# A change to a kernel

A Trainium2 kernel in Tile. Each change is traced through the code before it is run; then its result is given, and at the end why.

## The inputs

From the reference program:

~~~python
D_MODEL = 1024
BATCH = 1
SEQ = 1024
DEPTH = 2
CTX_LEN = 256
GRID_W = 64
Q_BLOCK = 128
ROPE_THETA = 10000.0
NORM_EPS = 1e-6
N_MIXERS = 2
GQA_HEADS = 16
GQA_KV_HEADS = 4
GQA_GROUP = GQA_HEADS // GQA_KV_HEADS
GQA_HEAD_DIM = 64
GQA_WIDTH = GQA_HEADS * GQA_HEAD_DIM
GQA_KV_WIDTH = GQA_KV_HEADS * GQA_HEAD_DIM
GQA_IN_COLS = 2 * GQA_KV_WIDTH + 2 * GQA_WIDTH
GQA_CTX_COLS = 2 * GQA_KV_WIDTH
MLA_HEADS = 16
MLA_NOPE = 64
MLA_ROPE = 32
MLA_V = 64
MLA_Q_LORA = 384
MLA_KV_LORA = 256
MLA_WIDTH = MLA_HEADS * MLA_V
MLA_CTX_COLS = MLA_KV_LORA + MLA_ROPE
MLA_IN_COLS = MLA_CTX_COLS + MLA_Q_LORA + MLA_WIDTH
kernel_name = "hybrid_gqa_mla_diffusion_block"
_drawn_inputs = setup_inputs
def setup_inputs(seed: int = 0) -> dict:
    key = jax.random.key(seed)
    ks = jax.random.split(key, 24)
    D = D_MODEL
    return {
        "x": _normal(ks[0], (BATCH, SEQ, D), 1.0),
        "c": _normal(ks[1], (BATCH, D), 1.0),
        "ctx": _normal(ks[2], (BATCH, CTX_LEN, D), 1.0),
        "c_ctx": _normal(ks[3], (D,), 1.0),
        "l0_w_mod": _normal(ks[4], (D, 3 * D), 0.5 * D ** -0.5),
        "l0_b_mod": _normal(ks[5], (3 * D,), 0.01),
        "l0_norm": _gain(ks[6], D),
        "l0_w_in": _normal(ks[7], (D, GQA_IN_COLS), D ** -0.5),
        "l0_q_norm": _gain(ks[8], GQA_HEAD_DIM),
        "l0_k_norm": _gain(ks[9], GQA_HEAD_DIM),
        "l0_w_out": _normal(ks[10], (GQA_WIDTH, D), GQA_WIDTH ** -0.5),
        "l1_w_mod": _normal(ks[11], (D, 3 * D), 0.5 * D ** -0.5),
        "l1_b_mod": _normal(ks[12], (3 * D,), 0.01),
        "l1_norm": _gain(ks[13], D),
        "l1_w_in": _normal(ks[14], (D, MLA_IN_COLS), D ** -0.5),
        "l1_kv_a_norm": _gain(ks[15], MLA_KV_LORA),
        "l1_w_kv_b": _normal(ks[16], (MLA_KV_LORA, MLA_HEADS * (MLA_NOPE + MLA_V)), MLA_KV_LORA ** -0.5),
        "l1_q_a_norm": _gain(ks[17], MLA_Q_LORA),
        "l1_w_q_b": _normal(ks[18], (MLA_Q_LORA, MLA_HEADS * (MLA_NOPE + MLA_ROPE)), MLA_Q_LORA ** -0.5),
        "l1_q_norm": _gain(ks[19], MLA_NOPE + MLA_ROPE),
        "l1_k_nope_norm": _gain(ks[20], MLA_NOPE),
        "l1_k_rope_norm": _gain(ks[21], MLA_ROPE),
        "l1_w_out": _normal(ks[22], (MLA_WIDTH, D), MLA_WIDTH ** -0.5),
    }
def setup_inputs(seed=0):
    import zlib
    import numpy as np
    out = dict(_drawn_inputs(seed))
    spreads = {}
    factors = {'ctx': 8.0,
     'c_ctx': 3.369,
     'l0_b_mod': 8.0,
     'l0_norm': 8.0,
     'l0_q_norm': 8.0,
     'l0_k_norm': 8.0,
     'l1_b_mod': 8.0,
     'l1_norm': 8.0,
     'l1_kv_a_norm': 8.0,
     'l1_q_a_norm': 8.0,
     'l1_w_q_b': 4.025,
     'l1_q_norm': 8.0,
     'l1_k_nope_norm': 8.0,
     'l1_k_rope_norm': 21.726}
    for name, (base, spread) in spreads.items():
        noise = np.random.default_rng([zlib.crc32(name.encode()), seed]).standard_normal(out[name].shape)
        drawn = base * np.exp(spread * noise) if base else spread * noise
        out[name] = __import__('jax').numpy.asarray(drawn.astype(out[name].dtype))
    for name, factor in factors.items():
        out[name] = (out[name] * factor).astype(out[name].dtype)
    return out
~~~

## The kernel

This version passes the check below. Parts that the changes do not touch are left out, as marked.

~~~python
from contextlib import ExitStack
import numpy as np
import concourse.bass as bass
import concourse.tile as tile
from concourse import mybir
from concourse.masks import make_identity
from concourse._compat import with_exitstack
F32 = mybir.dt.float32
F32R = mybir.dt.float32r
BF16 = mybir.dt.bfloat16
AF = mybir.ActivationFunctionType
ALU = mybir.AluOpType
AX = mybir.AxisListType
PSUM = bass.MemoryType.PSUM
DRAM = bass.MemoryType.DRAM
P = 128
D = 1024
KT = D // P
NL = 1024
NC = 256
NT = NL + NC
TL = NL // P
TT = NT // P
# ... lines 24 to 27 left out
def hybrid_kernel(ctx: ExitStack, tc: tile.TileContext, ins: dict, out: bass.AP):
# ... lines 29 to 35 left out
    rawp = ctx.enter_context(tc.tile_pool(name="raw", bufs=3))
# ... lines 37 to 46 left out
    x1d = dram.tile([NT, D], F32, name="x1d")
    gated = [dram.tile([2, D], F32, name=f"gated{i}") for i in range(2)]
# ... lines 49 to 59 left out
    vd = [dram.tile([n, TT, P, 256], F32, name=f"vd{n}") for n in (1, 4)]
    sgd = [dram.tile([8, P, NT], F32, name="sgd0"), dram.tile([8, P, NL], F32, name="sgd1")]
    od = [dram.tile([8, P, NT], F32, name="od0"), dram.tile([8, P, NL], F32, name="od1")]
    def in_order(engine):
        return tc.manual_schedule(engines={engine})
# ... lines 65 to 67 left out
    def mm3(ps, lh, ll, rh, rl, ks, first=True, last=True, between=None):
        ks = list(ks)
        for i, k in enumerate(ks):
            pe.matmul(ps, lhsT=lh(k), rhs=rh(k), start=first and i == 0, stop=False)
# ... lines 72 to 75 left out
    def staged(items, *stages):
        items = list(items)
        held = {}
        for t in range(len(items) + len(stages) - 1):
            for j, stage in enumerate(stages):
# ... lines 81 to 85 left out
    def rstd_of(small, ss, n, tag):
        w = ss.shape[-1]
        ms = small.tile([P, w], F32, name=tag + "_ms", tag=tag + "_ms")
        dve.tensor_scalar(ms, ss, 1.0 / n, EPS, op0=ALU.mult, op1=ALU.add)
# ... lines 90 to 101 left out
    def load_weight(w, kt, c0, cols, share=2, slot=None, todo=None):
# ... lines 103 to 108 left out
        for k in range(0, kt, step):
            for c in range(0, cols, wid):
                n = min(step, kt - k)
                def piece(k=k, n=n, c=c):
                    r = rawp.tile([P, 1024], F32, name="wraw", tag="wraw")
                    rv = r[:, : n * wid].rearrange("p (k n) -> p k n", n=wid)
                    ks, cs = slice(k, k + n), slice(c, c + wid)
# ... lines 116 to 128 left out
    A = [const.tile([P, KT, 2], F32, name=f"A{i}") for i in range(2)]
    Bv = [const.tile([P, KT, 2], F32, name=f"B{i}") for i in range(2)]
    class ModPart:
# ... lines 132 to 135 left out
        def load(self, k, m=1):
            c0 = self.sec * D + self.part * self.n
# ... lines 138 to 150 left out
        def end(self):
            l, sec, st, n = self.l, self.sec, self.st, self.n
            cs = slice(self.part * n, self.part * n + n)
            if sec == 2:
                brow = self.rowp.tile([P, 512], F32, name="modbrow", tag="w512")[:2, :n]
                for r in range(2):
                    sp.dma_start(brow[r:r + 1, :],
                                 ins[f"l{l}_b_mod"][2 * D + cs.start:2 * D + cs.stop].rearrange("(o n) -> o n", o=1))
                pg = self.ps_tp.tile([P, 512], F32, name="tp", tag="tp")[:2, :n]
                pe.matmul(pg, lhsT=fold, rhs=st["row"], start=True, stop=True)
                dve.tensor_add(brow, pg, brow)
                sp.dma_start(gated[l][:, cs], brow)
                return
            t = self.ps_tp.tile([P, 512], F32, name="tp", tag="tp")
            nk = n // P
            for k in range(nk):
                pe.matmul(t[:, 2 * k:2 * k + 2], lhsT=st["row"][:, k * P:(k + 1) * P], rhs=fold, start=True, stop=True)
            tv = t[:, :2 * nk].rearrange("p (k j) -> p k j", j=2)
            k0 = nk * self.part
            ks = slice(k0, k0 + nk)
            bias = colsT[:, l, 8 * sec + k0:8 * sec + k0 + nk].unsqueeze(2).broadcast_to([P, nk, 2])
            if sec == 0:
                dve.tensor_tensor(Bv[l][:, ks, :], tv, bias, op=ALU.add)
            else:
                nw = colsT[:, l, 24 + k0:24 + k0 + nk].unsqueeze(2).broadcast_to([P, nk, 2])
                s1 = const.tile([P, 4, 2], F32, name="mods1", tag="mods1")[:, :nk, :]
                dve.tensor_tensor(s1, tv, bias, op=ALU.add)
                dve.scalar_tensor_tensor(A[l][:, ks, :], s1, 1.0, nw, op0=ALU.add, op1=ALU.mult)
    class Plan:
# ... lines 180 to 183 left out
        def run(self):
            engines = mybir.EngineType
            with tc.manual_schedule(engines={engines.PE, engines.Activation, engines.DVE, engines.Pool, engines.SP}):
                for _, _, fn, args in sorted(self.todo, key=lambda e: e[:2]):
                    fn(*args)
    def norm_rows(xt, small):
        junk = small.tile([P, D], BF16, name="junk", tag="junk", bufs=1)
        ss = small.tile([P, 1], F32, name="xss", tag="xss")
        act.activation(junk, xt, AF.Square, accum_out=ss)
        rs = rstd_of(small, ss, D, "x")
        dve.tensor_scalar(xt, xt, rs, None, op0=ALU.mult)
    def modulate(l, pair, xs, hT, ps_tp, tmpp, share=2, k2s=range(KT // 2)):
        cond = 1 if pair == 4 else 0
        hh, hl = hT[cond]
        cs = slice(0, 256) if cond else slice(pair * 256, pair * 256 + 256)
        for k2 in k2s:
# ... lines 200 to 205 left out
            for kk in range(2):
                k = 2 * k2 + kk
                dve.tensor_scalar(h[:, kk * 256:(kk + 1) * 256], t[:, kk * 256:(kk + 1) * 256],
                                  A[l][:, k, cond:cond + 1], Bv[l][:, k, cond:cond + 1], op0=ALU.mult, op1=ALU.add)
# ... lines 210 to 213 left out
    def h_cols(hT, tt):
        hh, hl = hT[0 if tt < TL else 1]
        cs = slice((tt % TL) * P, (tt % TL + 1) * P)
        return (lambda k: hh[:, k, cs]), (lambda k: hl[:, k, cs])
    def alloc_hT(st, name, n):
# ... lines 219 to 221 left out
        return tiles.tile([P, KT, n], F32R, name="hh"), tiles.tile([P, KT, n], F32R, name="hl")
    def gate_slice(l, c, m, s0, n, w, hT, ps_mm, wk):
        hh, hl = hT[0 if s0 < NL else 1]
        hs = slice(s0 % NL, s0 % NL + n)
        ms = slice(m * P, (m + 1) * P)
        ps = ps_mm.tile([P, 512], F32, name="mm", tag="mm")
        mm3(ps[:, :n], lambda k: w[0][:, k, ms], lambda k: w[1][:, k, ms],
            lambda k: hh[:, k, hs], lambda k: hl[:, k, hs], range(KT))
        th = wk.tile([P, 512], F32, name="gth", tag="w512")
        act.activation(th[:, :n], ps[:, :n], AF.Tanh, scale=0.5)
        dve.scalar_tensor_tensor(th[:, :n], th[:, :n], 1.0, ps[:, :n], op0=ALU.add, op1=ALU.mult)
        sp.dma_start(sgd[l][4 * c + m, :, s0:s0 + n], th[:, :n])
    class Attention:
# ... lines 235 to 265 left out
        def load_v(self, u):
            key, w = u["vg"], self.ops["vw"]
            if key not in self.vcache:
                v = self.vp.tile([P, TT, w], F32, name="v", tag="v")
# ... lines 270 to 321 left out
        def do_scores(self, u, kt, p, between):
# ... lines 323 to 325 left out
            for j, (lh, rf) in enumerate(prods):
# ... lines 327 to 332 left out
        def pair_sum(self, p2):
            t = self.ap.tile([P, 1024], F32, name="acd", tag="acd", bufs=2)
            for n in range(2):
                ns = slice(n * 512, n * 512 + 512)
# ... lines 337 to 371 left out
        def finish(self, u):
# ... lines 373 to 377 left out
            def parts(dst):
                if lat:
                    r = slice(64 * u["par"], 64 * u["par"] + 64)
                    return [(slice(64 * n, 64 * n + 64), dst[u["pair"], r, 512 * n:512 * n + 512], lambda t: t)
                            for n in range(2)]
                g = u["g"]
                return [(slice(0, P), dst[2 * g:2 * g + 2, :, NL:].rearrange("a p n -> p a n"),
# ... lines 385 to 388 left out
            def total():
                t = s["av"]
                for i, part in enumerate(s["total"]):
# ... lines 392 to 398 left out
                self.later((4, spread), (6, scale), (9, store))
            def spread():
                nonlocal rb, sg
                rb = op.tile([P, 512], F32, name="rb", tag="rb", bufs=1)
                sg = op.tile([P, 512], F32, name="sg", tag="sg", bufs=1)
                for rows, src, view in parts(sgd[l]):
                    sp.dma_start(view(sg[rows, :]), src)
                for n in range(2):
                    sp.dma_start(rb[64 * n:64 * n + 64, :], rrow[n:n + 1, :].broadcast_to([64, 512]))
            def scale():
                pool.tensor_mul(rb, rb, sg)
                pool.tensor_mul(o, o, rb)
            def store():
                for rows, dst, view in parts(od[l]):
                    sp.dma_start(dst, view(o[rows, :]))
            self.totals.append(total)
        def run_turns(self):
            while self.turns:
                self.turns.pop(0)()
        def run(self, lead, ahead, extra, tail):
            count = lead
            parts = None
            with tc.manual_schedule(engines={mybir.EngineType.PE, mybir.EngineType.DVE, mybir.EngineType.Activation}):
                for t, u in enumerate(self.units):
                    kts = u["kts"]
                    for v in self.units[t:t + 2]:
                        self.load_v(v)
                    while self.started < min(t + 1 + ahead, len(self.units)):
                        self.start_unit()
                    whole = len(kts) > 4
                    cut = 6 if u is self.last_lat else 0
                    def one_more():
                        nonlocal count
                        count += 1
                        self.maxima(count, t + 1 + ahead)
                    for group in (kts[:cut], kts[cut:]):
                        if not group:
                            continue
                        end = group[-1] == kts[-1]
                        final = t == len(self.units) - 1 and end
                        p2s = [self.pp.tile([P, 2, 1024], F32, name="p", tag="p", bufs=5) for _ in range(len(group) // 2)]
                        ps = [p2[:, a, :] for p2 in p2s for a in range(2)]
                        late = not whole and t >= len(self.units) - 2
                        n1 = len(ps) - (4 if whole and end else 2 if late else 0)
                        for i, kt in enumerate(group):
                            self.run_deferred(self.step)
                            self.do_scores(u, kt, ps[i], one_more)
                            self.step += 1
                            if i < n1:
                                self.add_up(u, [ps[i]], [])
                        if final:
                            tail()
                        self.run_turns()
                        if late or final:
                            self.add_up(u, [], ps[n1:])
                        elif n1 < len(ps):
                            sums = [self.pair_sum(p2) for p2 in p2s[n1 // 2:]]
                            self.add_up(u, *(([], sums) if cut else (sums, [])))
                        if final:
                            self.run_deferred(self.step + 2)
                        while self.totals:
                            self.totals.pop(0)()
                        if t % 2 and end:
                            if parts:
                                parts()
                            parts = extra.pop(0)() if extra else None
                        self.do_av(u, group, ps)
                        self.step += (2 + len(group)) // 3
                while self.totals:
                    self.totals.pop(0)()
            self.run_deferred(self.step)
        def flush(self):
            self.run_deferred(1 << 30)
    def fetch_o(l, tt, r, ks):
        cs = slice(tt * P, (tt + 1) * P)
        sp.dma_start(r.rearrange("p (k n) -> p k n", n=P)[:, ks, :], od[l][ks, :, cs].rearrange("k p n -> p k n"))
    def fetch_first(l, n):
        rs = [rawp.tile([P, D], F32, name="oraw", tag="wraw") for _ in range(n)]
        for tt, r in enumerate(rs):
            fetch_o(l, tt, r, slice(0, KT - 1))
# ... lines 479 to 491 stand in the diff
                gb[cond] = gp.tile([P, D], F32, name="gb", tag="gb")
                sp.dma_start(gb[cond], gated[l][cond:cond + 1, :].broadcast_to([P, D]))
            sp.dma_start(t[2], resid(tt))
        def split_o(t, r, ks):
            oh, ol = t[:2]
            rv = r.rearrange("p (k n) -> p k n", n=P)[:, ks, :]
            act.copy(oh[:, ks, :], rv)
            dve.tensor_sub(ol[:, ks, :], rv, raw(oh[:, ks, :]))
        def mult(t, ks, first, last, halves=(0, 1)):
            oh, ol, xt, ys = t
            for n in halves:
                wh, wl = ws[n]
                mm3(ys[n], lambda k: oh[:, k, :], lambda k: ol[:, k, :],
                    lambda k: wh[:, k, :], lambda k: wl[:, k, :], ks, first, last)
        def add(tt, t):
            oh, ol, xt, ys = t
            cond = 0 if tt < TL else 1
            for n in range(2):
                ns = slice(n * 512, (n + 1) * 512)
                yt = op.tile([P, 512], F32, name="yt", tag="yt", bufs=2)
                dve.tensor_mul(yt, ys[n], gb[cond][:, ns])
                (dve if n else pool).tensor_add(xt[:, ns], xt[:, ns], yt)
                if tt == nt - 1 and by_half:
                    sink(tt, xt, ns)
# ... lines 516 to 547 stand in the diff
    w_in0 = ins["l0_w_in"]
    st0 = ExitStack()
    stP = ExitStack()
    ps_mm = stP.enter_context(tc.tile_pool(name="psmm0", bufs=4, space=PSUM, reuse_waits="tile"))
    stT = ExitStack()
    ps_tp = stT.enter_context(tc.tile_pool(name="pstp0", bufs=3, space=PSUM, reuse_waits="tile"))
    ps_mod = stT.enter_context(tc.tile_pool(name="psmod0", bufs=1, space=PSUM, reuse_waits="tile"))
    right = dict(side="right", reuse_waits="tile")
    lat = st0.enter_context(tc.tile_pool(name="hlat0", bufs=1, reuse_waits="tile"))
    pad(lat, 96)
    hT = [(lat.tile([P, KT, NL], F32R, name="hh"), lat.tile([P, KT, NL], F32R, name="hl")), None]
    s32 = stT.enter_context(tc.tile_pool(name="conds", bufs=1, **right)).tile([P, KT, 32], F32, name="s32")
    pool.memset(s32, 0.0)
    stR, stM, stX = ExitStack(), ExitStack(), ExitStack()
    small = stR.enter_context(tc.tile_pool(name="sml0", bufs=3, **right))
    wk = stR.enter_context(tc.tile_pool(name="wk0", bufs=6, **right))
    tab = stR.enter_context(tc.tile_pool(name="tab0", bufs=1, **right))
    sg2 = []
    xp = stX.enter_context(tc.tile_pool(name="xp0", bufs=4, **right))
    mp = [stM.enter_context(tc.tile_pool(name="modw", bufs=1, reuse_waits="tile"))]
    plan = Plan()
    def cond_load():
        rows = wk.tile([P, 512], F32, name="condrows", tag="w512")[:16, :P]
        act.dma_start(rows[0:8, :], ins["c"][0].rearrange("(a p) -> a p", p=P))
        act.dma_start(rows[8:16, :], ins["c_ctx"].rearrange("(a p) -> a p", p=P))
        return rows
    def cols_load():
        rows = wk.tile([P, 512], F32, name="colrows", tag="w512")[:64, :P]
        for l in range(2):
            act.dma_start(rows[32 * l:32 * l + 24, :], ins[f"l{l}_b_mod"].rearrange("(a p) -> a p", p=P))
            act.dma_start(rows[32 * l + 24:32 * l + 32, :], ins[f"l{l}_norm"].rearrange("(a p) -> a p", p=P))
        return rows
    def cond_setup(rows):
        dve.reduce_sum(fold, ident.rearrange("p (j i) -> p i j", j=4)[:, 0:2, :], axis=AX.X)
        t = ps_tp.tile([P, 512], F32, name="tp", tag="tp")[:, :16]
        pe.transpose(t, rows, ident[:16, :16])
        th = const.tile([P, 16], F32, name="condth")
        act.activation(th, t, AF.Tanh, scale=0.5)
        u = const.tile([P, 16], F32, name="condu")
        dve.scalar_tensor_tensor(u, th, 1.0, t, op0=ALU.add, op1=ALU.mult)
        dve.tensor_scalar(s32[:, :, 0:2], u.rearrange("p (j k) -> p k j", k=KT), 0.5, None, op0=ALU.mult)
    def cols_setup(rows):
        t = ps_tp.tile([P, 512], F32, name="tp", tag="tp")[:, :64]
        pe.transpose(t, rows, ident[:64, :64])
        dve.tensor_copy(colsT, t.rearrange("p (l j) -> p l j", l=2))
    xs = {}
    def x_load(tt):
        if tt in (4, 5):
            xs[tt] = mp[0].tile([P, 4, 256], F32, name="mraw", tag="mraw", bufs=4).rearrange("p k n -> p (k n)")
        else:
            xs[tt] = xp.tile([P, D], F32, name="xt", tag="xt")
        sp.dma_start(xs[tt], x_in[tt * P:(tt + 1) * P, :] if tt < TL else ctx_in[(tt - TL) * P:(tt - TL + 1) * P, :])
    def x_norm(tt, t, steps=(0, 1.0, 1.7)):
        st = {}
        def squares():
            junk = small.tile([P, D], BF16, name="junk", tag="junk", bufs=1)
            st["ss"] = small.tile([P, 1], F32, name="xss", tag="xss")
            act.activation(junk, xs[tt], AF.Square, accum_out=st["ss"])
        def root():
            st["rs"] = rstd_of(small, st["ss"], D, "x")
        def scale():
            dve.tensor_scalar(xs[tt], xs[tt], st["rs"], None, op0=ALU.mult)
        for d, fn in zip(steps, (squares, root, scale)):
            plan.at(t + d, fn)
    def mod_group(pair, g, t, ts, on_act, low, d=0.45):
        cond = 1 if pair == 4 else 0
        cs = slice(0, 256) if cond else slice(pair * 256, pair * 256 + 256)
        st = {}
        def turn():
            st["t"] = ps_tp.tile([P, 512], F32, name="tp", tag="tp")
            for kk in range(2):
                for j in range(2):
                    k = 2 * g + kk
                    pe.transpose(st["t"][:, kk * 256 + j * P: kk * 256 + (j + 1) * P],
                                 xs[2 * pair + j][:, k * P:(k + 1) * P], ident)
        def scale():
            st["h"] = wk.tile([P, 512], F32, name="hmod", tag="w512")
            for kk in range(2):
                k = 2 * g + kk
                dst, src = (v[:, kk * 256:(kk + 1) * 256] for v in (st["h"], st["t"]))
# ... lines 628 to 630 left out
                else:
                    dve.tensor_scalar(dst, src, a, b, op0=ALU.mult, op1=ALU.add)
# ... lines 633 to 643 left out
    def tab_alloc():
        for nm in ("k", "q"):
            t = tab.tile([P, 2, TL, 64], F32, name=f"rope_{nm}")
# ... lines 647 to 649 left out
    def tab_load():
        sp.dma_start(tabs["q"][3], ins["rope0"].rearrange("p (a t d) -> p a t d", a=2, t=TL))
    def tab_cos(nm):
        cw, _, w, _ = tabs[nm]
        pool.tensor_mul(cw, tabs["q"][0], w.unsqueeze(1).broadcast_to([P, TL, 64]))
    def tab_sin(nm):
        _, sw, w, _ = tabs[nm]
        for h in range(2):
            for s_ in range(2):
                o_ = h * 32 + s_ * 16
                i_ = h * 32 + (1 - s_) * 16
                pool.tensor_mul(sw[:, :, o_:o_ + 16], tabs["q"][1][:, :, o_:o_ + 16],
                                w[:, i_:i_ + 16].unsqueeze(1).broadcast_to([P, TL, 16]))
    ws = {}
    def weight(nm, c0, begin, loads, splits, shares=(2, 2, 2, 2)):
        pieces, held = [], []
        def alloc():
            ws[nm] = load_weight(w_in0, KT, c0, 512, 2, todo=pieces)
# ... lines 668 to 672 left out
    def products(nm, tt, i):
        if i == 0:
            acc[nm, tt] = ps_mm.tile([P, 512], F32, name="mm", tag="mm")
# ... lines 676 to 678 left out
    def finish_tile(nm, tt, e, nh, tabset, dst_h, dst_l, pair0, late=0):
# ... lines 680 to 690 left out
        def gains():
# ... lines 692 to 699 left out
            if tt < TL:
# ... lines 701 to 714 left out
        cs = slice(tt * P, (tt + 1) * P)
# ... lines 716 to 741 left out
    def gate_tile(c, m, s0, slot):
        n = min(512, NT - s0)
        hs = slice(s0 % NL, s0 % NL + n)
        ms = slice(m * P, (m + 1) * P)
        step = 2 * 512 // n
        st = {}
        def part(k0):
            if k0 == 0:
                st["ps"] = ps_mm.tile([P, 512], F32, name="mm", tag="mm")
            hh, hl = hT[0 if s0 < NL else 1]
            w = ws[f"g{c}"]
            mm3(st["ps"][:, :n], lambda k: w[0][:, k, ms], lambda k: w[1][:, k, ms],
                lambda k: hh[:, k, hs], lambda k: hl[:, k, hs], range(k0, k0 + step), k0 == 0, k0 + step == KT)
# ... lines 755 to 757 left out
        def times():
            th = st["th"]
            dve.scalar_tensor_tensor(th[:, :n], th[:, :n], 1.0, st["ps"][:, :n], op0=ALU.add, op1=ALU.mult)
        def store():
            sp.dma_start(sgd[0][4 * c + m, :, s0:s0 + n], st["th"][:, :n])
        for i in range(KT // step):
            plan.at(slot + i, part, i * step)
        e = slot + KT // step
# ... lines 766 to 782 left out
    def mod_rows(sec, q, t, rows, end, second=0.05):
# ... lines 784 to 787 left out
        plan.at(us(end), m.end)
    plan.at(us(0), lambda: rows.update(cond=cond_load(), cols=cols_load()))
    mod_load(0, 0, 0.1)
    for tt in range(2):
# ... lines 792 to 826 left out
    for g, times in enumerate(((18.6, 21.27, 23.95, 25.5), (27.6, 29.2, 30.8, 32.3), (34.5, 36.7, 38.3, 39.8),
                               (41.2, 42.6, 44.0, 45.4))):
        for tt in range(4):
            plan.at(us(times[tt]), products, "kv", tt, g)
    def context_room():
        stM.close()
        cxt = st0.enter_context(tc.tile_pool(name="hctx0", bufs=1, reuse_waits="tile"))
        hT[1] = (cxt.tile([P, KT, NC], F32R, name="hhc"), cxt.tile([P, KT, NC], F32R, name="hlc"))
# ... lines 835 to 839 left out
    for tt in (4, 5):
# ... lines 841 to 844 left out
    for tt in (6, 7):
# ... lines 846 to 851 left out
    for tt in (8, 9):
        plan.at(15.7, x_load, tt)
        x_norm(tt, 30 + 3 * (tt - 8), (0, 1, 3))
    for tt in range(4):
        kv_tile(tt, (12.6, 13.8, 15.4, 17.7)[tt])
    slot = 16
    for tts in (range(6), range(6, TT)):
        for tt in tts:
# ... lines 860 to 869 left out
        for tt in tts:
# ... lines 871 to 873 left out
    for tt in range(TT):
# ... lines 875 to 882 left out
    for l, sec in ((0, 2), (1, 0), (1, 1), (1, 2)):
        for half in range(2):
            mh = ModPart(l, sec, half, 512, lambda: mp[0], 8, wk, ps_mod, ps_tp)
            for k in range(KT):
# ... lines 887 to 890 left out
            plan.at(at_step + 12.1, mh.end)
# ... lines 892 to 899 left out
    def l0_load(u, at):
        kp = at.kp
        g = u["g"]
        r = slice(64 * (g % 2), 64 * (g % 2) + 64)
# ... lines 904 to 916 left out
        if lat:
            h = u["h"]
            r = slice(64 * (h % 2), 64 * (h % 2) + 64)
# ... lines 920 to 922 left out
        else:
            for par in range(2):
                r = slice(64 * par, 64 * par + 64)
                cs = slice(512 * par, 512 * par + 512)
# ... lines 927 to 932 left out
    def l0_scores(s, kt):
        ks = slice(kt * P, (kt + 1) * P)
# ... lines 935 to 937 left out
    for g in range(4):
        of_g = []
        for j in range(2):
            for par in range(2):
                of_g.append(dict(kind="lat", g=g, h=4 * g + 2 * j + par, pair=2 * g + j, par=par,
                                 vg=(0, 0), vc=64 * g, kts=list(range(TT))))
        units += of_g
    ctxu = [dict(kind="ctx", g=g, vg=(0, 0), vc=64 * g, kts=[8, 9]) for g in range(4)]
    for g, pos in ((0, 4), (1, 9), (3, 18), (2, 19)):
        units.insert(pos, ctxu[g])
    at = Attention(0, units, dict(scale=0.125, load=l0_load, scores=l0_scores, kbufs=2, qbufs=3, vw=256))
    stE = ExitStack()
    with tc.tile_pool(name="wkg0a", bufs=4, **right) as wkg:
        for m in range(2, 4):
            for s0 in range(0, NT, 512):
                gate_slice(0, 0, m, s0, min(512, NT - s0), ws["g0"], hT, ps_mm, wkg)
    at.open_early(stE)
    at.start_unit()
    pieces = []
    wo = [load_weight(ins["l0_w_out"], KT, 0, 512, 0, todo=pieces)]
    with tc.tile_pool(name="wkg0b", bufs=2, **right) as wkg:
        for m in range(4):
            for s0 in range(0, NT, 512):
                gate_slice(0, 1, m, s0, min(512, NT - s0), ws["g1"], hT, ps_mm, wkg)
                if m or s0 == 1024:
                    at.maxima(at.done + 4, 2)
                at.step += 1
                at.run_turns()
                if s0 == 512:
                    pieces.pop(0)()()
    stP.close()
    st0.close()
    wo.append(load_weight(ins["l0_w_out"], KT, 512, 512, 0, todo=pieces))
    stL, stLP = ExitStack(), ExitStack()
    at.open_late(stL, stLP)
    first = []
    at.run(28, 3, pieces, lambda: first.extend(fetch_first(0, 2)))
    stLP.close()
    stE.close()
    w_in1 = ins["l1_w_in"]
    stl, stc, stP = ExitStack(), ExitStack(), ExitStack()
    stT = ExitStack()
    rpsum = dict(space=PSUM, reuse_waits="tile")
    ps_mm = stP.enter_context(tc.tile_pool(name="psmm1", bufs=4, **rpsum))
    ps_tp = stT.enter_context(tc.tile_pool(name="pstp1", bufs=4, **rpsum))
    stQ, stK = ExitStack(), ExitStack()
    qtab = stQ.enter_context(tc.tile_pool(name="tab1b", bufs=1, **right))
    xcp = stK.enter_context(tc.tile_pool(name="xc1", bufs=2, **right))
    gains1 = qtab.tile([P, 768], F32, name="gains1")
    rope1 = qtab.tile([P, 2 * TL * 32 + 1], F32, name="rope1")
    pad(qtab, 220)
    def tables1():
        sp.dma_start(gains1, ins["gains1"].broadcast_to([P, 768]))
        sp.dma_start(rope1, ins["rope1"])
    with ExitStack() as st:
        xp = st.enter_context(tc.tile_pool(name="xpp0", bufs=3, **right))
        gp = st.enter_context(tc.tile_pool(name="gp0", bufs=1, **right))
        wk = st.enter_context(tc.tile_pool(name="wk1a", bufs=2, **right))
        small = st.enter_context(tc.tile_pool(name="sml1a", bufs=3, **right))
        pad(small, 224)
        stO = ExitStack()
        op = stO.enter_context(tc.tile_pool(name="opp0", bufs=3, **right))
        hold = []
        hT1 = []
        def flush(upto):
            while len(hold) >= upto and hold:
                pair, xs = hold.pop(0)
                modulate(1, pair, xs, hT1, ps_tp, wk)
        xs_of = {}
        def sink0(tt, xt):
            if tt < TL:
                sp.dma_start(x1d[tt * P:(tt + 1) * P, :], xt)
            norm_rows(xt, small)
            xs_of.setdefault(tt // 2, []).append(xt)
            if tt == 3:
                tables1()
            if tt % 2 == 0:
                flush(1)
            elif tt < TL:
                hold.append((tt // 2, xs_of[tt // 2]))
        def started0():
            at.flush()
            stL.close()
# ... lines 1021 to 1027 stand in the diff
    def proj1(tt, w, cols):
        ps = ps_mm.tile([P, 512], F32, name="mm", tag="mm")
        lh, ll = h_cols(hT, tt)
        mm3(ps[:, :cols], lh, ll, lambda k: w[0][:, k, :], lambda k: w[1][:, k, :], range(KT))
        return ps
    w_qa, w_q, w_kva, w_kr = (gains1[:, a:b] for a, b in ((0, 384), (384, 480), (480, 736), (736, 768)))
    cosB, sinB = (rope1[:, a * TL * 32:(a + 1) * TL * 32].rearrange("p (t d) -> p t d", t=TL) for a in range(2))
    w_kn = rope1[:, 2 * TL * 32:]
    done_q = {}
    with ExitStack() as st:
        wk = st.enter_context(tc.tile_pool(name="wk1b", bufs=3, **right))
        sg2 = st.enter_context(tc.tile_pool(name="stg1a", bufs=2, **right))
        latp = st.enter_context(tc.tile_pool(name="latp1a", bufs=3, **right))
        small = st.enter_context(tc.tile_pool(name="sml1b", bufs=3, **right))
        plan = Plan()
        def weight1(slot, w, kt, c0, cols, order, begin, splits, share=2):
            pieces, held = [], {}
            def alloc():
                slot.extend(load_weight(w, kt, c0, cols, share, todo=pieces))
            plan.at(begin, alloc)
            for n, i in enumerate(order):
                plan.at(begin + 0.01 * n, lambda i=i: held.update({i: pieces[i]()}))
                plan.at(splits[n], lambda i=i: held[i]())
        wkvr, wkvb, wqa = [], [], []
        weight1(wkvr, w_in1, KT, 0, 288, range(3), -20, (-5, -4, -3))
        weight1(wkvb, ins["l1_w_kv_b"], 2, 0, 2048, (0, 2, 1, 3), -2.9, (1.5, 5, 8.7, 10.35), 1)
        def group(k2):
            modulate(1, 4, xs_of[4], hT, ps_tp, wk, 2, (k2,))
        for k2, b in enumerate((25.5, 35.5, 45.5, 55.5)):
            plan.at(b, group, k2)
        def compress(tt, b):
            st = {}
            def mult():
                st["ps"] = proj1(tt, wkvr, 288)
            def squares():
                ps = st["ps"]
                st["ss"] = ss = small.tile([P, 2], F32, name="kvss", tag="kvss")
                sq = wk.tile([P, 512], F32, name="sq", tag="w512")
                act.activation(sq[:, :256], ps[:, :256], AF.Square, accum_out=ss[:, 0:1])
                act.activation(sq[:, 256:288], ps[:, 256:288], AF.Square, accum_out=ss[:, 1:2])
            def power():
                ss = st["ss"]
                ms = small.tile([P, 2], F32, name="kvms", tag="kvms")
                dve.tensor_scalar(ms[:, 0:1], ss[:, 0:1], 1.0 / 256, EPS, op0=ALU.mult, op1=ALU.add)
                dve.tensor_scalar(ms[:, 1:2], ss[:, 1:2], 1.0 / 32, EPS, op0=ALU.mult, op1=ALU.add)
                st["rs"] = small.tile([P, 2], F32, name="kvrs", tag="kvrs")
                pool.tensor_tensor(st["rs"], ms, mhalf[:, :2], op=ALU.pow)
            def gains():
                ps, rs = st["ps"], st["rs"]
                st["kn"] = kn = wk.tile([P, 288], F32, name="kvn", tag="kvn", bufs=2)
                dve.scalar_tensor_tensor(kn[:, 256:288], ps[:, 256:288], rs[:, 1:2], w_kr, op0=ALU.mult, op1=ALU.mult)
                dve.scalar_tensor_tensor(kn[:, :256], ps[:, :256], rs[:, 0:1], w_kva, op0=ALU.mult, op1=ALU.mult)
                if tt < TL:
                    r_ = kn[:, 256:288]
                    t2 = small.tile([P, 2, 2, 8], F32, name="krt2", tag="krt2")
                    rv = r_.rearrange("p (a s d) -> p a s d", a=2, s=2)
                    sv = sinB[:, tt, :].rearrange("p (a s d) -> p a s d", a=2, s=2)
                    for s_ in range(2):
                        pool.tensor_mul(t2[:, :, s_, :], rv[:, :, 1 - s_, :], sv[:, :, s_, :])
                    t3 = small.tile([P, 32], F32, name="krt3", tag="krt3")
                    pool.tensor_mul(t3, r_, cosB[:, tt, :])
                    pool.tensor_add(r_, t3, t2.rearrange("p a s d -> p (a s d)"))
            plan.at(b, mult)
            plan.at(b + 3.3, squares)
            plan.at(b + 4.4, power)
            plan.at(b + 5.2, gains)
            return st
        def latent(tt, st, b):
            cs = slice(tt * P, (tt + 1) * P)
            def turn():
                kn = st["kn"]
                st["tp"] = tp = ps_tp.tile([P, 512], F32, name="tp", tag="tp")
                for j in range(2):
                    pe.transpose(tp[:, j * P:(j + 1) * P], kn[:, j * P:(j + 1) * P], ident)
                pe.transpose(tp[:32, 256:384], kn[:, 256:288], ident)
            def parts():
                tp = st["tp"]
                st["kvh"] = latp.tile([P, 2, P], F32R, name="kvh", tag="lat_h")
                st["kvl"] = latp.tile([P, 2, P], F32R, name="kvl", tag="lat_l")
                split(st["kvh"], st["kvl"], tp[:, :256].rearrange("p (a n) -> p a n", a=2))
# ... lines 1108 to 1114 left out
        def expand(tt, st, g2, b):
            hs = slice(8 * g2, 8 * g2 + 8)
            g = st[g2] = {}
            def mult(c):
                kvh, kvl = st["kvh"], st["kvl"]
                wh, wl = (w.rearrange("p k (h c d) -> p k h c d", c=2, d=64) for w in wkvb)
                g[c] = ps_mm.tile([P, 512], F32, name="mmkv"[:3 + c], tag="mm")
# ... lines 1122 to 1144 left out
        def store(tt, st, g2, b):
            cs = slice(tt * P, (tt + 1) * P)
# ... lines 1147 to 1162 left out
        for p_ in range(TT + 3):
            b = (0, 3.3, 6.6)[p_] if p_ < 3 else 10 * p_ - 12
            if p_ < TT:
                sts[p_] = compress(p_, b)
            if 0 <= p_ - 1 < TT:
                latent(p_ - 1, sts[p_ - 1], (9.9, 11.2)[p_ - 1] if p_ < 3 else b + 3.3)
            for g2 in range(2):
                if 0 <= p_ - 2 < TT:
                    expand(p_ - 2, sts[p_ - 2], g2, b + (5 if p_ < 3 else 3.7) + 3.2 * g2)
                if 0 <= p_ - 3 < TT:
                    store(p_ - 3, sts[p_ - 3], g2, b + 6.4 + 3.2 * g2)
        def q_first(tt, b):
# ... lines 1175 to 1183 left out
            def gains():
                done_q[tt] = qn = rawp.tile([P, 1024], F32, name="qan", tag="wraw")[:, :384]
# ... lines 1186 to 1190 left out
        weight1(wqa, w_in1, KT, 288, 384, range(4), 81.3, (82.5, 85.2, 88.5, 91.5))
# ... lines 1192 to 1195 left out
    def l1_load(u, at):
        qp, kp = at.qp, at.kp
        h = u["h"]
        r = slice(64 * (h % 2), 64 * (h % 2) + 64)
# ... lines 1200 to 1211 left out
    def l1_scores(s, kt):
        ks = slice(kt * P, (kt + 1) * P)
# ... lines 1214 to 1217 left out
    for p_ in range(8):
        for par in range(2):
            h = 2 * p_ + par
            units.append(dict(kind="lat", h=h, pair=p_, par=par, vg=(h // 4, 128 * (h // 2 % 2)), vc=64 * par,
                              kts=list(range(TT))))
# ... lines 1223 to 1225 left out
    with ExitStack() as st:
# ... lines 1227 to 1232 left out
        cwq = tab.tile([P, TL, 96], F32, name="cwq")
        swq = tab.tile([P, TL, 32], F32, name="swq")
        dve.tensor_copy(cwq[:, :, 0:64], w_q[:, 0:64].unsqueeze(1).broadcast_to([P, TL, 64]))
        pool.tensor_mul(cwq[:, :, 64:96], cosB, w_q[:, 64:96].unsqueeze(1).broadcast_to([P, TL, 32]))
        for h in range(2):
            for s_ in range(2):
                o_ = h * 16 + s_ * 8
                i_ = h * 16 + (1 - s_) * 8
                pool.tensor_mul(swq[:, :, o_:o_ + 8], sinB[:, :, o_:o_ + 8],
                                w_q[:, 64 + i_:64 + i_ + 8].unsqueeze(1).broadcast_to([P, TL, 8]))
# ... lines 1243 to 1253 left out
        def q_latent(tt, qn):
            cs = slice(tt * P, (tt + 1) * P)
# ... lines 1256 to 1264 left out
        def q_fetch(tt, _):
            cs = slice(tt * P, (tt + 1) * P)
# ... lines 1267 to 1271 left out
        def q_expand(tt, c, w, lat):
            qah, qal = lat
            held = []
            for q4 in range(2):
                ns = slice(384 * q4, 384 * q4 + 384)
                ps = ps_mm.tile([P, 512], F32, name="mm", tag="mm")
# ... lines 1278 to 1298 left out
        def q_store(tt, c, held):
            cs = slice(tt * P, (tt + 1) * P)
# ... lines 1301 to 1312 left out
        wg = load_weight(w_in1, KT, 672, 512)
# ... lines 1314 to 1318 left out
        def gate(plan):
            def fn(tt, held):
                for _ in range(plan[tt]):
                    gate_slice(1, 0, *todo_g.pop(0), 512, wg, hT, ps_mm, wk)
# ... lines 1323 to 1325 left out
        staged(range(TL), q_compress, q_latent, later, expand(0), gate((0, 0, 0, 0, 0, 1, 1, 1)), later, store(0))
        wqb.append(load_weight(ins["l1_w_q_b"], 3, 768, 768))
        wg1 = load_weight(w_in1, KT, 1184, 512)
        staged(range(TL), q_fetch, expand(1), gate((0, 1, 0, 1, 0, 1, 1, 1)), store(1))
# ... lines 1330 to 1333 left out
    wo = [load_weight(ins["l1_w_out"], KT, 0, 512, 0, todo=pieces)]
    with tc.tile_pool(name="wkg1", bufs=4, **right) as wkg:
        at.start_unit()
        for c, m, s0 in [(0, *v) for v in todo_g] + [(1, *v) for v in slices]:
            gate_slice(1, c, m, s0, 512, (wg, wg1)[c], hT, ps_mm, wkg)
# ... lines 1339 to 1346 left out
    wo.append(load_weight(ins["l1_w_out"], KT, 512, 512, 0, todo=pieces))
    stL, stLP = ExitStack(), ExitStack()
    at.open_late(stL, stLP)
    first = []
    at.run(28, 2, pieces, lambda: first.extend(fetch_first(1, 3)))
    stLP.close()
    stE.close()
    with ExitStack() as st:
        op = st.enter_context(tc.tile_pool(name="opp1", bufs=4, **right))
        xp = st.enter_context(tc.tile_pool(name="xpp1", bufs=3, **right))
        gp = st.enter_context(tc.tile_pool(name="gp1", bufs=1, **right))
        ps_y = st.enter_context(tc.tile_pool(name="psy1", bufs=6, **rpsum))
        def sink1(tt, xt, ns=slice(0, D)):
            sp.dma_start(out[0, tt * P:(tt + 1) * P, ns], xt[:, ns])
# ... lines 1361 to 1363 left out
        out_proj(1, wo, lambda tt: x1d[tt * P:(tt + 1) * P, :], sink1, TL, op, lambda tt: xp, gp, ps_y, first, started1, True)
# ... lines 1365 to 1367 left out
def _rope(rot_dim):
# ... lines 1369 to 1377 left out
    return np.ascontiguousarray(t.reshape(2, TL, P, rot_dim).transpose(2, 0, 1, 3).reshape(P, -1))
def kernel(**inputs):
# ... lines 1380 to 1384 left out
    for i, d in enumerate((64, 32)):
# ... lines 1386 to 1391 left out
    out = nc.dram_tensor("out_0", (1, NL, D), F32, kind="ExternalOutput").ap()
# ... lines 1393 to 1396 left out
~~~

## The check

Each version is built for the chip and then run in the instruction-level simulator with its race detector on. The run must end, and the outputs must be finite and agree with the reference within bounds. A version can fail by a data race, a semaphore race, a deadlock, NaN or inf, wrong values, a read of memory that it has not written, or a refusal by the build. The simulator fills memory that was never written with NaN and refuses most reads of bytes that still belong to an earlier tile. Tile gives a tile its slot at its first write; tiles of one tag take their slots in the order in which the code first writes them, while other ready work may be reordered; a deadlock over slots is found when the kernel is built. The race detector takes semaphore waits and drains, with what follows from them, as order. Queue order serves between TensorE's matmuls and transposes, except in the row-tile case below; on another engine it does not order a compute instruction's write after an earlier compute instruction's read, whatever the distance. It also counts as data races, when nothing orders them, two engines on one PSUM bank and 32-partition quadrant, reads included; two matmuls from different row tiles of one tiling mode into one bank and quadrant; and two Pool instructions in which different Q7 cores both read or both write the same 16 partitions, the cores being counted from each operand's start partition. A wait on an engine's compute instruction covers its earlier compute instructions. Most reads of SBUF or PSUM bytes last written under another tensor's name are refused, padding included.

## Change 1, to the kernel above

~~~diff
--- before.py
+++ after.py
@@ -479,13 +479,22 @@
         return rs
     def out_proj(l, ws, resid, sink, nt, op, xp, gp, ps_y, first, started, by_half):
         gb = {}
-        together = len(first)
+        together, ahead = len(first), not l
         def load(tt):
             oh = op.tile([P, KT, P], F32R, name="oh", tag="oh")
             ol = op.tile([P, KT, P], F32R, name="ol", tag="ol")
-            xt = xp(tt).tile([P, D], F32, name="xt", tag="xt")
+            xt = None if ahead else xp(tt).tile([P, D], F32, name="xt", tag="xt")
             ys = [ps_y.tile([P, 512], F32, name="y", tag="mm") for _ in range(2)]
-            return oh, ol, xt, ys
+            return [oh, ol, xt, ys]
+        raws = {}
+        def fetch(tt):
+            if tt < nt:
+                raws[tt] = rawp.tile([P, D], F32, name="oraw", tag="wraw")
+                fetch_o(l, tt, raws[tt], slice(0, KT))
+        xts = {}
+        def x_begin(tt):
+            xts[tt] = xp(tt).tile([P, D], F32, name="xt", tag="xt")
+            load_x(tt, (None, None, xts[tt]))
         def load_x(tt, t):
             cond = 0 if tt < TL else 1
             if cond not in gb:
@@ -516,32 +525,55 @@
             if not (tt == nt - 1 and by_half):
                 sink(tt, xt)
         ready = [load(tt) for tt in range(together)]
+        if ahead:
+            for tt in range(together):
+                x_begin(tt)
+                ready[tt][2] = xts[tt]
+            x_begin(together)
         for tt, t in enumerate(ready):
             split_o(t, first[tt], slice(0, KT - 1))
         started()
         for tt, t in enumerate(ready):
             fetch_o(l, tt, first[tt], slice(KT - 1, KT))
             split_o(t, first[tt], slice(KT - 1, KT))
-        for tt, t in enumerate(ready):
-            load_x(tt, t)
+        if ahead:
+            for i in range(3):
+                fetch(together + i)
+        else:
+            for tt, t in enumerate(ready):
+                load_x(tt, t)
         for t in ready:
             mult(t, range(KT - 1), True, False)
+        def end(tt, t):
+            add(tt, t)
+            if ahead:
+                fetch(tt + together + 2 if tt else nt)
+                if tt >= together and tt % 2 == 0:
+                    for i in (tt + 1, tt + 2):
+                        if i < nt:
+                            x_begin(i)
+                    if tt + 3 == nt - 1:
+                        x_begin(nt - 1)
         for tt in range(together):
             mult(ready[tt], range(KT - 1, KT), False, True)
-            add(tt, ready[tt])
+            end(tt, ready[tt])
         pair = {}
         for tt in range(together, nt):
             t = load(tt)
-            r = rawp.tile([P, D], F32, name="oraw", tag="wraw")
-            fetch_o(l, tt, r, slice(0, KT))
+            if ahead:
+                r, t[2] = raws[tt], xts[tt]
+            else:
+                r = rawp.tile([P, D], F32, name="oraw", tag="wraw")
+                fetch_o(l, tt, r, slice(0, KT))
             split_o(t, r, slice(0, KT))
-            load_x(tt, t)
-            if nt > TL and tt >= TL:
+            if not ahead:
+                load_x(tt, t)
+            if ahead and tt >= TL:
                 pair[tt] = t
                 mult(t, range(KT), True, True, (0,))
                 continue
             mult(t, range(KT), True, True)
-            add(tt, t)
+            end(tt, t)
         for tt, t in pair.items():
             mult(t, range(KT), True, True, (1,))
             add(tt, t)
@@ -1021,7 +1053,8 @@
             hT1.append(alloc_hT(stl, "hlat1", NL))
         def resid0(tt):
             return x_in[tt * P:(tt + 1) * P, :] if tt < TL else ctx_in[(tt - TL) * P:(tt - TL + 1) * P, :]
-        out_proj(0, wo, resid0, sink0, TT, op, lambda tt: xp if tt < TL else xcp, gp, ps_mm, first, started0, False)
+        with in_order(mybir.EngineType.SP):
+            out_proj(0, wo, resid0, sink0, TT, op, lambda tt: xp if tt < TL else xcp, gp, ps_mm, first, started0, False)
         stO.close()
         hT1.append(alloc_hT(stc, "hctx1", NC))
     hT = hT1
~~~

### Trace

1. The hunks in order.
 - `out_proj` head: `ahead = not l`. `load` returns a list whose xt is None when ahead. New are `raws`/`fetch` (rawp tag "wraw", bufs=3) and `xts`/`x_begin` (tag "xt": xpp0 bufs=3, xc1 bufs=2, plus `gb`, gp bufs=1).
 - After `ready`: `x_begin(0)`, `(1)`, `(2)` come before `started()`; `fetch(2..4)` comes after the last slices.
 - `end`: `add` plus prefetch of later raws and xts.
 - Main loop: takes r and t[2] from the dictionaries. The pair condition becomes `ahead and tt >= TL`.
 - Call site: layer 0 runs under `in_order(mybir.EngineType.SP)`.

2. Indices in layer 0: together=2 (`fetch_first(0, 2)`), nt=10. `fetch(tt + together + 2 if tt else nt)` parses as (tt+4) if tt else 10. Initial fetches are 2, 3, 4. end(0) fetches nothing, end(1) fetches 5, end(2) 6, end(3) 7, end(4) 8, end(5) 9, and end(6) and end(7) nothing. The uses `raws[2]`..`raws[9]` all come later than their fetches.
 x_begin: 0, 1, 2 at the start; end(2) gives 3, 4; end(4) gives 5, 6; end(6) gives 7, 8 and, as 6+3 == 9, also 9. `xts[tt]` exists at every use, with no double load. Closed.

3. rawp, three slots. first[0], first[1] and raws[2] hold them. raws[3] needs first[0] released, whose last reader is `split_o(t, first[tt], slice(KT - 1, KT))`, emitted before and fed by a `fetch_o` earlier on SP. raws[4] needs first[1] likewise.
 raws[5], at end(1), needs raws[2] released, but `split_o(t, r, ...)` for tt=2 is written after it. Does SP, in order, block something that split needs? split_o(2) needs raws[2], whose DMA is earlier on SP, and the third oh/ol slot (opp0 bufs=3), which is free. It runs on ACT and DVE, which `in_order` does not pin here, so the wait ends.
 Middle trip, end(4): fetch(8) waits for split_o(5). That needs raws[5] (issued at end(1)) and the oh slot of tile 2, released by mult(2). mult(2) needs ys(2), whose PSUM slots are freed by add(0). No later SP entry is needed.
 Last, end(5): fetch(9) waits for split_o(6), with raws[6] issued at end(2) and oh freed by mult(3). Closed.

4. xpp0, three slots. xt(0), xt(1), xt(2) fill it. x_begin(3) wants xt(0) released. Its accessors are add(0), the x1d store, `norm_rows` and `modulate(1, 0, ...)`. sink0(1) appends pair 0 to `hold`; sink0(2) runs `flush(1)`, which emits modulate of pair 0. `end` calls `add` (thus sink0(2)) before `x_begin(3)`, so every accessor precedes it. xt(4) takes the slot of xt(1) the same way.
 Would xt(3), sitting behind fetch(6) on SP, be needed by what fetch(6) waits for? fetch(6) waits for split_o(3), which needs raws[3] and oh freed by mult(0), not xt(3). Closed.
 end(4): flush emits pair 1, freeing xt(2) and xt(3) for 5 and 6. end(6): pair 2 frees xt(4) and xt(5), so 7 goes in; 8 and 9 take the two xc1 slots. modulate of pair 3 comes at sink0(8), and nothing waits for its slot.

5. gp, one slot. `gb[0]` is first written in x_begin(0). x_begin(8), inside end(6), creates `gb[1]` before add(7) is written, and add(7) reads `gb[cond][:, ns]` of gb[0]. Is that a stale read or a deadlock? The dictionary keeps both handles, and the release of gb[0] depends on all its accessors, add(7) included, so gb[1]'s DMA waits for add(7)'s multiplies.
 SP stops there. Does add(7) need a later SP entry? raws[7] came at end(3). xt(7) is issued just before x_begin(8). oh(7) needs mult(4), and ys(7) needs add(5). The yt pair it takes is freed by the adds into xt(6), already issued. SP resumes with gb[1], xt(8), xt(9), store(7). Tiles 8 and 9 read gb[1] only in the pair loop after add(7). Closed without a cycle.

6. Early x_begin before `started()`. Could xt(0) on the SP queue wait for deferred attention work whose own DMAs (`spread`, `store`) now stand behind it? xpp0 and gp were opened while stL was still open, so they cannot lie on stL's bytes; they can lie on pools closed earlier (stLP, stE). `at.flush()` runs after those closed and its `spread` calls `op.tile(...)`, so that `op` pool must still be open then, and in SBUF `scale` and `store` touch only o, rb and sg. `rb` and `sg` are seen to come from `op`; where `o` and `rrow` are made is left out. On the printed lines nothing deferred touches a closed pool.
 The prefetched data, x, ctx and gated[0], do not depend on the flush.

7. DRAM order. Every `fetch` comes after `started()`, whose flush issues the remaining `od` stores, so reads of od follow its writes in the program and Tile waits on completion semaphores. The Trainium skill's page "DMA: Bandwidth & Descriptors" says that two DMAs on one queue are not ordered by it; the order rests on those semaphores and not on in_order. x1d stores read xt before `norm_rows` rewrites it; both accesses are tracked. The reload of a slot waits for the release, which includes that store.

8. SP order with sink0(3): store(3), then `tables1()`, then fetch(7). The tables go to pools already open, and their readers come later. gains1 and rope1 may wait for old tenants of their bytes, all emitted before. fetch(7) waits for split_o(4), which needs raws[4] and oh freed by mult(1). No cycle.

9. PSUM. ps_mm has four banks and ys are created in the same sequence as before. For 8 and 9, half 0 of both then half 1 of both uses exactly four tiles, with half 0 of both freed by add(6) and half 1 of both by add(7). The changed condition selects tt=8, 9 as before. Matmul flags are unchanged: range(7) with start, then k=7 with stop.

10. Layer 1: ahead False, nt=8. `load` makes xt, `load_x` runs where it did, and `end` reduces to `add`. The old pair condition was false at nt=8, and the new one is false too. The list unpacks as the tuple did, and `t[:2]` works. No tile grows and no pool count changes, so space is unaltered.

11. Weighing. The riskiest accesses are the gb[1] write ahead of add(7)'s read of gb[0] in a one-slot pool, and raws[5] ahead of split_o(2), with SP pinned in order. The first closes because `x_begin(7)` precedes `x_begin(8)` in `for i in (tt + 1, tt + 2)` and raws[7] is fetched at end(3); the second because raws[2] is fetched first and oh has a third slot. The remaining doubt is the left-out pool placement behind step 6. The forecast is that the version passes.

Verdict before the run: it passes the check (chance of passing: 86 in 100).

### Result

The version passed the check. It also gave the right result on a Trainium2 chip.

## Why change 1 passed

A near version produced NaN or inf:

~~~text
NonfiniteError: od0_97 has 8192 nan elements, 6.25%
~~~

From that version to this one:

~~~diff
--- before.py
+++ after.py
@@ -530,5 +530,4 @@
                 x_begin(tt)
                 ready[tt][2] = xts[tt]
-            fetch(together)
             x_begin(together)
         for tt, t in enumerate(ready):
@@ -539,6 +538,6 @@
             split_o(t, first[tt], slice(KT - 1, KT))
         if ahead:
-            fetch(together + 1)
-            fetch(together + 2)
+            for i in range(3):
+                fetch(together + i)
         else:
             for tt, t in enumerate(ready):
~~~

The place where this could most easily have broken is the first prefetched read of `od[0]`. `fetch` reads all eight slices with `fetch_o(l, tt, raws[tt], slice(0, KT))`, but when `out_proj` starts, the last slice is not complete: `fetch_first` takes only `slice(0, KT - 1)`, and `started0` runs `at.flush()`, which issues the deferred attention stores. The passing version issues `fetch(together + i)` only after `started()`, behind the tiles' own `slice(KT - 1, KT)` reads.

The near version had `fetch(together)` beside `x_begin(together)`, before `started()`. Its message reports 8192 nan elements, 6.25%, in a tensor named for `od0`. One fetch covers 8 x 128 x 128 = 131072 elements, and 8192 is 6.25% of that: 64 rows by 128 columns, one head's half of one slice. The likely half is that of the last latent head, in slice 7, still waiting in the deferred list. The rule comes from the code and the check: a DRAM read written before its store in program order gets no dependency on it, and unwritten memory is NaN.

The x, ctx and `gated[0]` loads may precede `started()`, since none of them reads `od`. Later fetches wait on `rawp` slots whose readers need no later SP entry.

The trace in hindsight. The forecast was right. Step 7 decided it: "Every `fetch` comes after `started()`, whose flush issues the remaining `od` stores". The near run confirms that this placement matters. Step 11 named the `gb[1]` write and `raws[5]` as the riskiest accesses instead; both closures hold, but the near version broke on the `od` read. Step 6 rested partly on left-out lines (where `o` and `rrow` are made, and the pool placement); the passing build and run settle that doubt for the check, and the chip's right result supports it. The absence of a slot cycle under `in_order`, argued in steps 3 to 5 and 8, is settled by the build.

To carry over. When a change prefetches a DRAM tile ahead of a call that flushes deferred work, check which slices of that tile the flush still has to store, and keep any read that covers them after the flush in program order.
